# Column traversal order of the gate/up matmuls in two feed-forward stages (layer 0 first FFN, layer 1 second FFN)

A Trainium2 kernel in raw Bass, reviewed for correctness before it was run.

## The reference

~~~python
import jax, jax.numpy as jnp
from jax import lax
import numpy as np
D_MODEL = 1024
BATCH = 1
SEQ = 256
DEPTH = 2
ATT_HEADS = 4
D_ATT = D_MODEL // 2
ATT_DV = D_ATT // ATT_HEADS
ATT_DK = ATT_DV // 2
CC_CH = D_MODEL // 4
CC_GROUPS = 4
CC_K = 31
SC_CH = D_MODEL // 4
SC_K = 3
D_MIX = D_ATT + CC_CH + SC_CH
Q_COLS = ATT_HEADS * 2 * ATT_DK
K_COLS = ATT_HEADS * 2 * ATT_DK
V_COLS = ATT_HEADS * ATT_DV
CC_COLS = 2 * CC_CH
SC_COLS = 3 * SC_CH
D_IN = Q_COLS + K_COLS + V_COLS + CC_COLS + SC_COLS
D_FF = ((8 * D_MODEL // 3 + 255) // 256) * 256
MEM_LEN = 256
XA_HEADS = 4
XA_HD = D_MODEL // XA_HEADS
Q_BLOCK = 128
EPS = 1e-6
kernel_name = "hymba_style_diffattn_conformer_shortconv_hybrid"
def rms_norm(x, g):
    xf = x.astype(jnp.float32)
    y = xf * lax.rsqrt(jnp.mean(xf * xf, axis=-1, keepdims=True) + EPS)
    return (y * g.astype(jnp.float32)).astype(x.dtype)
def layer_norm(x, g, b):
    xf = x.astype(jnp.float32)
    mu = jnp.mean(xf, axis=-1, keepdims=True)
    var = jnp.mean(jnp.square(xf - mu), axis=-1, keepdims=True)
    y = (xf - mu) * lax.rsqrt(var + EPS)
    return (y * g.astype(jnp.float32) + b.astype(jnp.float32)).astype(x.dtype)
def swiglu(h, w_gate, w_up, w_down):
    return (jax.nn.silu(h @ w_gate) * (h @ w_up)) @ w_down
def causal_depthwise_conv(u, w):
    k_w, c = w.shape
    return lax.conv_general_dilated(
        u, w[:, None, :].astype(u.dtype), window_strides=(1,), padding=[(k_w - 1, 0)],
        dimension_numbers=("NWC", "WIO", "NWC"), feature_group_count=c)
def diff_attention(q, k, v, lam, slopes):
    b, t = q.shape[0], q.shape[1]
    n_blocks = t // Q_BLOCK
    kpos = jnp.arange(t)
    scale = ATT_DK ** -0.5
    def block(i):
        start = i * Q_BLOCK
        qb = lax.dynamic_slice_in_dim(q, start, Q_BLOCK, axis=1)
        s = jnp.einsum("bqhcd,bkhcd->bhcqk", qb, k).astype(jnp.float32) * scale
        dist = (start + jnp.arange(Q_BLOCK))[:, None] - kpos[None, :]
        bias = -slopes[:, None, None] * dist.astype(jnp.float32)[None]
        s = jnp.where((dist >= 0)[None, None, None], s + bias[None, :, None], -jnp.inf)
        p = jax.nn.softmax(s, axis=-1)
        a = p[:, :, 0] - lam * p[:, :, 1]
        return jnp.einsum("bhqk,bkhd->bqhd", a.astype(v.dtype), v)
    out = lax.map(block, jnp.arange(n_blocks))
    return jnp.moveaxis(out, 0, 1).reshape(b, t, ATT_HEADS, ATT_DV)
def setup_inputs(seed: int = 0) -> dict:
    key = jax.random.key(seed)
    ks = iter(jax.random.split(key, 40))
    def nrm(shape, scale):
        return jax.random.normal(next(ks), shape, jnp.float32) * scale
    def gain(shape):
        return 1.0 + nrm(shape, 0.02)
    L, D, F = DEPTH, D_MODEL, D_FF
    return {
        "x": nrm((BATCH, SEQ, D), 1.0),
        "mem": nrm((BATCH, MEM_LEN, D), 1.0),
        "ffn1_norm": gain((L, D)),
        "ffn1_w_gate": nrm((L, D, F), D ** -0.5),
        "ffn1_w_up": nrm((L, D, F), D ** -0.5),
        "ffn1_w_down": nrm((L, F, D), F ** -0.5),
        "mix_norm": gain((L, D)),
        "w_in": nrm((L, D, D_IN), D ** -0.5),
        "lam_q1": nrm((L, ATT_DK), 0.1),
        "lam_k1": nrm((L, ATT_DK), 0.1),
        "lam_q2": nrm((L, ATT_DK), 0.1),
        "lam_k2": nrm((L, ATT_DK), 0.1),
        "diff_subln": gain((L, ATT_DV)),
        "cc_dw": nrm((L, CC_K, CC_CH), CC_K ** -0.5),
        "cc_dw_b": nrm((L, CC_CH), 0.01),
        "cc_ln_g": gain((L, CC_CH)),
        "cc_ln_b": nrm((L, CC_CH), 0.01),
        "sc_dw": nrm((L, SC_K, SC_CH), SC_K ** -0.5),
        "w_out": nrm((L, D_MIX, D), D_MIX ** -0.5),
        "xa_norm": gain((L, D)),
        "mem_norm": gain((L, D)),
        "xa_wq": nrm((L, D, XA_HEADS * XA_HD), D ** -0.5),
        "xa_wkv": nrm((L, D, 2 * XA_HEADS * XA_HD), D ** -0.5),
        "xa_wo": nrm((L, XA_HEADS * XA_HD, D), D ** -0.5),
        "ffn2_norm": gain((L, D)),
        "ffn2_w_gate": nrm((L, D, F), D ** -0.5),
        "ffn2_w_up": nrm((L, D, F), D ** -0.5),
        "ffn2_w_down": nrm((L, F, D), F ** -0.5),
        "final_norm": gain((D,)),
    }
def reference(x, mem, ffn1_norm, ffn1_w_gate, ffn1_w_up, ffn1_w_down, mix_norm, w_in,
              lam_q1, lam_k1, lam_q2, lam_k2, diff_subln, cc_dw, cc_dw_b, cc_ln_g, cc_ln_b,
              sc_dw, w_out, xa_norm, mem_norm, xa_wq, xa_wkv, xa_wo, ffn2_norm, ffn2_w_gate,
              ffn2_w_up, ffn2_w_down, final_norm):
    b, t, _ = x.shape
    slopes = 2.0 ** (-8.0 * jnp.arange(1, ATT_HEADS + 1, dtype=jnp.float32) / ATT_HEADS)
    for l in range(DEPTH):
        x = x + 0.5 * swiglu(rms_norm(x, ffn1_norm[l]), ffn1_w_gate[l], ffn1_w_up[l], ffn1_w_down[l])
        z = rms_norm(x, mix_norm[l]) @ w_in[l]
        zq, zk, zv, zc, zs = jnp.split(
            z, np.cumsum([Q_COLS, K_COLS, V_COLS, CC_COLS])[:].tolist(), axis=-1)
        lam_init = 0.8 - 0.6 * float(np.exp(-0.3 * l))
        lam = (jnp.exp(jnp.sum(lam_q1[l].astype(jnp.float32) * lam_k1[l].astype(jnp.float32)))
               - jnp.exp(jnp.sum(lam_q2[l].astype(jnp.float32) * lam_k2[l].astype(jnp.float32)))
               + lam_init)
        q = zq.reshape(b, t, ATT_HEADS, 2, ATT_DK)
        k = zk.reshape(b, t, ATT_HEADS, 2, ATT_DK)
        v = zv.reshape(b, t, ATT_HEADS, ATT_DV)
        o_att = diff_attention(q, k, v, lam, slopes)
        o_att = (rms_norm(o_att, diff_subln[l]) * (1.0 - lam_init)).reshape(b, t, D_ATT)
        ca, cg = jnp.split(zc, 2, axis=-1)
        u = ca * jax.nn.sigmoid(cg)
        u = causal_depthwise_conv(u, cc_dw[l]) + cc_dw_b[l]
        o_cc = jax.nn.silu(layer_norm(u, cc_ln_g[l], cc_ln_b[l]))
        gb, gc, hs = jnp.split(zs, 3, axis=-1)
        o_sc = gb * causal_depthwise_conv(gc * hs, sc_dw[l])
        x = x + jnp.concatenate([o_att, o_cc, o_sc], axis=-1) @ w_out[l]
        hq = (rms_norm(x, xa_norm[l]) @ xa_wq[l]).reshape(b, t, XA_HEADS, XA_HD)
        kv = rms_norm(mem, mem_norm[l]) @ xa_wkv[l]
        mk, mv = jnp.split(kv.reshape(b, MEM_LEN, 2, XA_HEADS, XA_HD), 2, axis=2)
        mk, mv = mk[:, :, 0], mv[:, :, 0]
        s = jnp.einsum("bqhd,bmhd->bhqm", hq, mk).astype(jnp.float32) * (XA_HD ** -0.5)
        p = jax.nn.softmax(s, axis=-1).astype(mv.dtype)
        o = jnp.einsum("bhqm,bmhd->bqhd", p, mv).reshape(b, t, XA_HEADS * XA_HD)
        x = x + o @ xa_wo[l]
        x = x + 0.5 * swiglu(rms_norm(x, ffn2_norm[l]), ffn2_w_gate[l], ffn2_w_up[l], ffn2_w_down[l])
    return rms_norm(x, final_norm)
_drawn_inputs = setup_inputs
def setup_inputs(seed=0):
    import zlib
    import numpy as np
    out = dict(_drawn_inputs(seed))
    spreads = {}
    factors = {'ffn1_norm': 3.739,
     'lam_q1': 3.103,
     'lam_k2': 2.801,
     'diff_subln': 4.854,
     'cc_dw_b': 7.347,
     'cc_ln_g': 6.607,
     'cc_ln_b': 8.0,
     'xa_norm': 8.0,
     'mem_norm': 8.0,
     'ffn2_norm': 6.05,
     'final_norm': 2.745}
    for name, (base, spread) in spreads.items():
        noise = np.random.default_rng([zlib.crc32(name.encode()), seed]).standard_normal(out[name].shape)
        drawn = base * np.exp(spread * noise) if base else spread * noise
        out[name] = __import__('jax').numpy.asarray(drawn.astype(out[name].dtype))
    for name, factor in factors.items():
        out[name] = (out[name] * factor).astype(out[name].dtype)
    return out
~~~

## The kernel before

This version passed the check below.

Parts that the change does not touch are left out, as marked.

~~~python
from contextlib import ExitStack
import concourse.bass as bass
from concourse import mybir
F32 = mybir.dt.float32
F32R = mybir.dt.float32r
BF16 = mybir.dt.bfloat16
ALU = mybir.AluOpType
ACT = mybir.ActivationFunctionType
AX_X = mybir.AxisListType.X
P = 128
EPS = 1e-6
NORMS = ("ffn1_norm", "mix_norm", "xa_norm", "ffn2_norm", "mem_norm")
D, T, L, F = 1024, 256, 2, 2816
HEADS, DK, DV = 4, 64, 128
CC, KC, KS = 256, 31, 3
XH, XD = 4, 256
KD = D // P
TT = T // P
N = 512
CF = P
STEPS = F // CF
LAST = STEPS - 1
BLOCK = 2048
RING = 3 * BLOCK
LOADS = 16
SLOTS_H = 4
OUT_ORDER = (3, 2, 0, 1)
AHEAD = 0
PIECES = ((0, 4),)
FFN_BLOCKS = 3 * STEPS
MIDDLE = 11 + 8 + 4 + 4 + 4
NB = 2 * FFN_BLOCKS + MIDDLE
NIN, NKV, NOUT, NQ, NO = 13, 8, 4, 6, 4
X_PARTS = ((0, 1), (1, 2), (2, 4), (4, 6), (6, 8))
# ... lines 35 to 41 left out
def late_parts(l, f, c):
    if (l, f) != (0, 0) or c not in (2, 3):
        return ((0, 8),)
    return ((0, 2), (2, 4), (4, 8)) if c == 2 else ((0, 4), (4, 8))
def layer_blocks(l):
    def ffn(f):
        stage = f"ffn{f + 1}"
        for ks, c in head_order(4 * l + 3 * f):
            yield (stage, ("gu", c) + ks), 256 * (ks[1] - ks[0])
        for c in range(2, STEPS):
            for ks in late_parts(l, f, c):
                yield (stage, ("gu", c) + ks), 256 * (ks[1] - ks[0])
            if c % 2 and c < STEPS - 2:
                yield (stage, ("down", c - 3)), D
                yield (stage, ("down", c - 2)), D
        for c in range(STEPS - 4, STEPS - 2):
            yield (stage, ("down", c)), D
        yield (stage, ("last",)), 2 * D
    yield from ffn(0)
    for stage, n in (("in", NIN), ("kv", NKV), ("out", NOUT), ("q", NQ), ("o", NO)):
        for i in range(n):
            yield (stage, i), BLOCK // 2 if stage in ("in", "q") and i < 4 else BLOCK
    yield from ffn(1)
RING_BLOCKS = [((l,) + name, width) for l in range(L) for name, width in layer_blocks(l)]
INDEX = {name: i for i, (name, width) in enumerate(RING_BLOCKS)}
def ring_places():
    place, before, at = [], [], 0
    for i, (_, w) in enumerate(RING_BLOCKS):
        at = 0 if at + w > RING else at
        same = [j for j in range(i) if place[j] < at + w and at < place[j] + RING_BLOCKS[j][1]]
        place.append(at)
        before.append(max(same) + 1 if same else 0)
        at += w
    return place, before
PLACE, BEFORE = ring_places()
LINE = 64
SHIFT = 16
GROUP = 1024
RING_APART = RING + LINE * (RING // GROUP)
def last_stage(l, stage):
    return (l, stage) == (L - 1, "ffn2")
def by_twos(l, stage, c):
    return last_stage(l, stage) or c == 2 or (l, stage, c) == (0, "ffn1", 5)
def hi_is_shifted(name):
    l, stage, piece = name
    if stage in ("ffn1", "ffn2"):
        return not (last_stage(l, stage) or (piece[0] == "gu" and by_twos(l, stage, piece[1])))
    return stage in ("out", "o")
def lo_is_shifted(name):
    stage, piece = name[1], name[2]
    if stage in ("ffn1", "ffn2") and piece[0] == "gu":
        return True
    return hi_is_shifted(name) or stage == "q" or (stage == "kv" and piece < 4) or (stage == "in" and piece in (7, 8))
def movement(name, shifted):
    if name[1:] == ("in", 6):
        return 3 * SHIFT
    return SHIFT if shifted(name) else 0
def places(shifted):
    place = []
    for i, (name, w) in enumerate(RING_BLOCKS):
        place.append(PLACE[i] + LINE * (PLACE[i] // GROUP) + movement(name, shifted))
        for j in range(i):
            apart = PLACE[j] + RING_BLOCKS[j][1] <= PLACE[i] or PLACE[i] + w <= PLACE[j]
            assert not apart or place[j] + RING_BLOCKS[j][1] <= place[i] or place[i] + w <= place[j]
    return place
PLACE_HI, PLACE_LO = places(hi_is_shifted), places(lo_is_shifted)
TRANSFERS = [2 if (name[1] == "q" and name[2] >= 4) or (name[1] == "in" and name[2] in (7, 8)) or (
    name[1] == "kv" and name[2] < 4) else 1 for name, _ in RING_BLOCKS]
def landed(i):
    return 16 * sum(TRANSFERS[j] for j in range(i % LOADS, i + 1, LOADS))
A_PAIR = (1, 0, 2, 3)
A_CC, A_SC, A_ATT = 0, 2, 4
C_GAIN = 0
C_SUB = C_GAIN + 8 * len(NORMS)
C_CCW = C_SUB + 1
C_CCB = C_CCW + 2 * KC
C_LNG = C_CCB + 2
C_LNB = C_LNG + 2
C_SCW = C_LNB + 2
C_LAM = C_SCW + 2 * KS
C_INIT = C_LAM + 4 * DK
C_REST = C_INIT + 1
NPAR = C_REST + 1
K_ID = 0
K_MEAN = K_ID + P
K_DIST = K_MEAN + P
NCONST = K_DIST + TT * T
MASKED = 1e30
# ... lines 130 to 139 left out
def hymba_kernel(nc, x_d, mem_d, memT_d, w_d, par_d, const_d, fin_d, out_d):
    ctx = ExitStack()
    with ctx:
        def sb(name, shape, dt=F32):
            return ctx.enter_context(nc.sbuf_tensor(name, shape, dt))
        def sem(name):
            return ctx.enter_context(nc.semaphore(name))
        def overlay(first, second):
            with nc.sbuf_tensor(*first) as early:
                pass
            return early, ctx.enter_context(nc.sbuf_tensor(*second))
# ... lines 151 to 156 left out
        a = sb("a", [P, KD, 2, T], F32R)
        a_hi, a_lo = a[:, :, 0, :], a[:, :, 1, :]
        hT_hi = sb("hT_hi", [P, SLOTS_H, T], F32R)
        hT_lo = sb("hT_lo", [P, SLOTS_H, T], F32R)
# ... lines 161 to 249 left out
        GG = ctx.enter_context(nc.psum_tensor("G", [P, 4, N], F32))
        G = [GG[:, i, :] for i in range(4)]
        DD = ctx.enter_context(nc.psum_tensor("D", [P, 4, N], F32))
        DB = [DD[:, i, :] for i in range(4)]
# ... lines 254 to 307 left out
        conv_pe = signals("conv_pe", ["uT", "sT", "gbT", "mean", "var"])
        conv_act = signals("conv_act", ["sig", "uT", "gbc", "sT", "gbT", "sc0", "acchi", "schi", "sqhi", "std",
                                        "cchi"])
        conv_dve = signals("conv_dve", ["u", "gch", "sc", "acc", "acclo", "sq", "sclo", "sqlo", "norm", "cclo"])
        att_pe = signals("att_pe", "kT0 kT1 S0 S1 S2 aT0 pv0 aT1 pv1 aT2 pv2 oT0 oT1".split())
        att_act = signals("att_act", ("q0 q1 k kT v elam exp0 kv0 kv1 aT0 exp1 kv2 o0 sso0 kv3 aT1 exp2 on0 kv4 aT2 o1 kv5 "
                                      "oT0 oT1").split())
        att_dve = signals("att_dve", ("lam2 qlo0 qlo1 klo max0 biased1 max1 lam a0 kvlo0 kvlo1 max2 a1 kvlo2 a2 kvlo3 kvlo4 sso1 kvlo5 on1 "
                                      "oT0 oT1").split())
        att_pool = signals("att_pool", ["bias", "ro0", "ro1"])
        xa_pe = signals("xa_pe", "q0 S0 S1 pT0 pT1 pv0 S2 pv1 S3 pT2 pT3 pv2 pv3".split())
        xa_act = signals("xa_act", "hq0 hq1 exp0 exp1 hq2 pT0 hq3 pT1 oT0 oT1 exp2 exp3 pT2 pT3 oT2 oT3".split())
        xa_dve = signals("xa_dve", "hq0 hq1 max0 p0 max1 p1 pT0 hq2 hq3 pT1 oT0 max2 oT1 p2 max3 p3 pT2 pT3 oT2 oT3".split())
        SCALE = DK ** -0.5
        XSCALE = XD ** -0.5
        GROUPS = ((0, 0, 4), (1, 0, 2), (1, 2, 2))
        SLOPES = [2.0 ** (-8.0 * (h + 1) / HEADS) for h in range(HEADS)]
        def part(i):
            return slice(PLACE[i], PLACE[i] + RING_BLOCKS[i][1])
        def part_hi(i):
            return slice(PLACE_HI[i], PLACE_HI[i] + RING_BLOCKS[i][1])
        def part_lo(i):
            return slice(PLACE_LO[i], PLACE_LO[i] + RING_BLOCKS[i][1])
        def heads(l, stage):
            return [i for i, ((bl, bs, n), _) in enumerate(RING_BLOCKS)
                    if (bl, bs) == (l, stage) and (n in (0, 1, 2, 3) if stage in ("in", "q") else n[0] == "gu" and n[1] < 2)]
        def after_ffn(l, f):
            return heads(l, "in") if f == 0 else heads(l + 1, "ffn1") if l + 1 < L else []
        def last_of(l, stage):
            n = {"ffn1": ("last",), "ffn2": ("last",), "out": NOUT - 1, "o": NO - 1}[stage]
            return INDEX[l, stage, n]
        LAST_STAGES = ("ffn1", "out", "o", "ffn2")
        FACTORS = (0.5, 1.0, 1.0, 0.5)
        ENDS = ((0, 0, N), (0, N, D), (1, 0, N), (1, N, D))
        def gu_end(l, f, c):
            ks = head_parts(4 * l + 3 * f)[-1] if c < 2 else late_parts(l, f, c)[-1]
            return INDEX[l, f"ffn{f + 1}", ("gu", c) + ks] + 1
        def chunk(l, f, c):
            return 2 * STEPS * l + STEPS * f + c + 1
        def twos(l, f, c):
            return by_twos(l, f"ffn{f + 1}", c)
        def summed(l, f, c):
            stages = [(j // 2, j % 2) for j in range(2 * l + f + 1)]
            return sum(twos(*s, n) for s in stages for n in range(c + 1 if s == (l, f) else STEPS))
        def two_banks(l, f, c):
            return slice(0, 2) if last_stage(l, f"ffn{f + 1}") and c % 2 == 0 else slice(2, 4)
        def norms_by_token(q):
            return (0, 1, 2, None, None, 3, 4, None)[q] + 1
        def spread(q):
            return q % 4 in (0, 3)
        def gu_bank(l, f, c):
            return (c + sum(twos(l, f, n) for n in range(c))) % 4
        def banks_of(l, f, c):
            return (2, 3) if twos(l, f, c) else (gu_bank(l, f, c),)
        def banks_freed_by(l, f, c):
            return max(n for n in range(c) if set(banks_of(l, f, n)) & set(banks_of(l, f, c)))
        def gain(norm, k):
            c = C_GAIN + 8 * NORMS.index(norm) + k
            return par[:, c:c + 1]
        def col(c):
            return par[:, c:c + 1]
        def tok(t):
            return slice(t * P, (t + 1) * P)
        def first_x(k):
            return DB[k % 4][:, k // 4 * T:(k // 4 + 1) * T]
        STAT_BANKS = (DB[1], DB[1], DB[3], DB[1])
        def channels(d):
            return DB[d // 2][:, d % 2 * T:(d % 2 + 1) * T]
        STORED = ((0, 0, N), (0, N, D), (1, 0, N), (1, N, D))
        def x_columns(p):
            return slice(P * X_PARTS[p][0], P * X_PARTS[p][1])
        def x_landed(p):
            return 32 if p == 0 else 16
        def load_first_x(engine, t):
            engine.dma_start(x_rows[:, t, x_columns(0)], x_d[tok(t), x_columns(0)]).then_inc(s_x[0], 16)
        def load_x(engine, p):
            w = x_columns(p)
            engine.dma_start(x_rows[:, :, w], x_d[:, w].rearrange("(t p) n -> p t n", p=P)).then_inc(s_x[p], 16)
        def kv_banks(ch):
            return DB[2:4] if ch % 2 == 0 else G[0:2]
        K_BANKS = (DD[:, 2:4, :], GG[:, 0:2, :])
        def pair(bank):
            return bank[:, :].rearrange("p (k t) -> p k t", k=2)
        HQ = (GG[:, 0:2, :], GG[:, 2:4, :], DD[:, 0:2, :], DD[:, 2:4, :])
        XA_S = G
        XA_PT = (G[2], G[3], G[0], G[1])
        XA_O = G
        S_BANKS = (DD[:, 0:2, :], GG[:, 0:2, :], GG[:, 2:4, :])
        Q_BANKS = (GG[:, 2:4, :], GG[:, 0:2, :])
        AT, PV = DB[0], DB[1]
        MEAN, VAR = G[2], G[3]
        block = ctx.enter_context(nc.Block())
        @block.sync
        def _(sp):
            def source(i):
# ... lines 403 to 412 left out
                if stage[:3] != "ffn":
                    at = l * NB + FFN_BLOCKS + {"in": 0, "kv": 11, "out": 19, "q": 23, "o": 27}[stage]
                    at, start = (at + n, 0) if stage not in ("in", "q") else (
                        (at + n // 2, n % 2 * w) if n < 4 else (at + n - 2, 0))
                    return w_d[at:at + 1].rearrange("a p n -> p a n")[:, :, start:start + w]
# ... lines 418 to 429 left out
            def load(i):
# ... lines 431 to 433 left out
                if TRANSFERS[i] == 2:
                    to = w_raw[:, part(i)].rearrange("p (a k c) -> p a k c", a=2, k=4)
                    for a_ in range(2):
                        sp.dma_start(to[:, a_], src[a_]).then_inc(w_in[i % LOADS], 16)
                    return
                n = src.shape[1]
# ... lines 440 to 470 left out
            for i in (0, 1, 3):
                t, lo, hi = STORED[i]
                sp.wait_ge(s_fin[i], 1)
                sp.dma_start(out_d[tok(t), lo:hi], y[:, t, lo:hi]).then_inc(s_out, 16)
            sp.wait_ge(s_out, 2 * 16 * TT)
        @block.gpsimd
# ... lines 477 to 527 left out
        def _(act):
            A = nc.scalar.activation
# ... lines 530 to 558 left out
            def mean_squares(q):
                act.wait_ge(s_stat, norms_by_token(q) - 1)
                A(mean_sq[:, :], STAT_BANKS[q % 4][:, 0:TT], ACT.Copy).then_inc(s_ssq, 1)
            def copy_first_x(banks):
                act.wait_ge(s_alo, KD)
                for j in banks:
# ... lines 565 to 666 left out
            def mixer(l):
# ... lines 668 to 726 left out
                def exp(g):
                    t, _, n = GROUPS[g]
                    W = P * (t + 1)
# ... lines 730 to 873 left out
            def scaled(i):
                t, lo, hi = STORED[i]
                act.wait_ge(s_recip, t + 1)
                act.wait_ge(s_gained, t + 1)
                A(y[:, t, lo:hi], y[:, t, lo:hi], ACT.Copy, scale=rinv[:, t:t + 1]).then_inc(s_fin[i], 1)
            for p, (t, lo, hi) in enumerate(ENDS):
                act.drain()
# ... lines 881 to 891 left out
            t, lo, hi = STORED[2]
            act.dma_start(out_d[tok(t), lo:hi], y[:, t, lo:hi]).then_inc(s_out, 16)
        @block.vector
        def _(dve):
            V = nc.vector
# ... lines 897 to 1064 left out
            def mixer(l):
# ... lines 1066 to 1163 left out
                def scores(g):
                    t, h0, n = GROUPS[g]
                    W = P * (t + 1)
# ... lines 1167 to 1184 left out
                def combine(g):
                    t, h0, n = GROUPS[g]
                    W = P * (t + 1)
# ... lines 1188 to 1366 left out
            def gained_and_scaled(i):
                t, lo, hi = STORED[i]
                V.scalar_tensor_tensor(y[:, t, lo:hi], DB[2 * (lo // N) + t][:, :], rinv[:, t:t + 1], fing[:, lo:hi],
                                       ALU.mult, ALU.mult).then_inc(s_fin[i], 1)
            def scaled(i):
                t, lo, hi = STORED[i]
                V.tensor_scalar(y[:, t, lo:hi], y[:, t, lo:hi], rinv[:, t:t + 1], None, ALU.mult).then_inc(s_fin[i], 1)
            def inverse(t):
                dve.wait_ge(s_root, t + 1)
# ... lines 1376 to 1388 left out
        def _(pe):
            M = nc.tensor.matmul
            TR = nc.tensor.transpose
# ... lines 1392 to 1394 left out
            def high_weights_of(i):
                pe.wait_ge(s_hi, i)
                return w_hi[:, part_hi(i)]
            def product(out, hi, lo, whi, wlo, start, stop, between=None):
                M(out, hi, whi, start=start, stop=False)
                if between is not None:
                    between()
                M(out, hi, wlo, start=False, stop=False)
                return M(out, lo, whi, start=False, stop=stop)
            def begin_wide(l, stage, i, ahi, bank, cols):
                whi, wlo = weights(INDEX[l, stage, i])
                M(bank[:, 0:cols], ahi[:, 0, tok(0)], whi[:, 0:cols], start=True, stop=False)
                M(bank[:, 0:cols], ahi[:, 0, tok(0)], wlo[:, 0:cols], start=False, stop=False)
            def wide(l, stage, i, ahi, alo, banks, ks, cols=N, ready=None, between=None, at_end=None, begun=False):
                whi, wlo = weights(INDEX[l, stage, i])
                for n, k in enumerate(ks):
                    if n == 2 and between is not None:
                        between()
                    if ready is not None:
                        pe.wait_ge(s_alo, ready + k + 1)
                    for t in range(TT):
                        if begun and (k, t) == (0, 0):
                            M(banks[0][:, 0:cols], alo[:, 0, tok(0)], whi[:, 0:cols], start=False, stop=False)
                            continue
                        last = product(banks[t][:, 0:cols], ahi[:, k, tok(t)], alo[:, k, tok(t)],
                                       whi[:, n * cols:(n + 1) * cols], wlo[:, n * cols:(n + 1) * cols],
                                       k == 0, k == KD - 1, between=at_end if (k, t) == (ks[-1], TT - 1) else None)
                last.then_inc(s_blk, 1)
            def high_channel_products(d, hi, lo, whi, n, k, start):
                w = slice(n * D + d * P, n * D + (d + 1) * P)
                M(channels(d), whi[:, w], hi[:, k, :], start=start and d % 2 == 0, stop=False, skip_group_check=True)
                M(channels(d), whi[:, w], lo[:, k, :], start=False, stop=False, skip_group_check=True)
            def channel_products(d, hi, lo, whi, wlo, n, k, start, stop, begun=False):
                w = slice(n * D + d * P, n * D + (d + 1) * P)
                if not begun:
                    high_channel_products(d, hi, lo, whi, n, k, start)
                return M(channels(d), wlo[:, w], hi[:, k, :], start=False, stop=stop, skip_group_check=True)
            def first_down(l, stage, i, hi, lo, ks, between, begun=False):
                whi, wlo = weights(INDEX[l, stage, i])
                for d in range(KD):
                    if d == 4:
                        between()
                    for n, k in enumerate(ks):
                        last = channel_products(d, hi, lo, whi, wlo, n, k, n == 0, False, begun=begun and (d, n) == (0, 0))
                last.then_inc(s_blk, 1)
            def down(l, stage, i, hi, lo, ks, start, between=None, midway=None):
                whi, wlo = weights(INDEX[l, stage, i])
                for n, k in enumerate(ks):
                    if n == 1 and between is not None:
                        between()
                    for d in range(KD):
                        if (n, d) == (1, KD // 2) and midway is not None:
                            midway()
                        last = channel_products(d, hi, lo, whi, wlo, n, k, start and n == 0, False)
                last.then_inc(s_blk, 1)
            def last_down(q, hi, lo, ks):
                whi, wlo = weights(last_of(q // 4, LAST_STAGES[q % 4]))
                for d in range(KD):
                    for n, k in enumerate(ks):
                        last = channel_products(d, hi, lo, whi, wlo, n, k, False, n == 1)
                    if d in (1, 3, 5):
                        last.then_inc(s_bank, 1)
                last.then_inc(s_blk, 1)
            def token_products(c, t, hi, lo, whi, wlo, n, k, stop):
                w = slice(n * D + c * N, n * D + (c + 1) * N)
                M(DB[2 * c + t][:, :], hi[:, k, tok(t)], whi[:, w], start=False, stop=False, skip_group_check=True)
                M(DB[2 * c + t][:, :], hi[:, k, tok(t)], wlo[:, w], start=False, stop=False, skip_group_check=True)
                return M(DB[2 * c + t][:, :], lo[:, k, tok(t)], whi[:, w], start=False, stop=stop, skip_group_check=True)
            def token_down(l, stage, i, hi, lo, k):
                whi, wlo = weights(INDEX[l, stage, i])
                for c in range(2):
                    for t in range(TT):
                        last = token_products(c, t, hi, lo, whi, wlo, 0, k, False)
                last.then_inc(s_blk, 1)
            def residual_by_token():
                pe.wait_ge(s_spread, 2 * L - 1)
                for k in range(KD):
                    for t in range(TT):
                        M(DB[2 * (k // 4) + t][:, k % 4 * P:(k % 4 + 1) * P], x[:, k, tok(t)], ident,
                          start=k % 4 == 0, stop=False, is_transpose=True, skip_group_check=True)
            def first_x_transposes(ks):
                p = [p[0] for p in X_PARTS].index(ks[0])
# ... lines 1477 to 1481 left out
            def mean_squares(q):
                pe.wait_ge(s_chsum, q)
                for t in range(TT):
                    last = M(STAT_BANKS[q % 4][:, t:t + 1], channel_sum[:, tok(t)], ones[:, 0:1], start=t == 0, stop=True,
                             skip_group_check=True)
                last.then_inc(s_stat, 1)
            def spread_mean_squares(q):
                pe.wait_ge(s_chsum, q)
                M(DB[1][:, 0:T], mean_r[:, :], spread_sum[:, 0, :], start=True, stop=False)
                M(DB[1][:, 0:T], mean_r[:, :], spread_sum[:, 1, :], start=False, stop=True).then_inc(s_bc, 1)
            def first_blocks(l, q):
                for i in range(4):
                    if i == 3:
                        mean_squares(q)
                    wide(l, "in", i, a_hi, a_lo, G[0:2], range(2 * i, 2 * i + 2), ready=8 * q)
            def head_columns(src, whi, wlo, tiles, banks, ks, width, ready=None, between=None, low_first=False, low=None):
                def high_weights(ks=ks, first=ks[0]):
                    for k in ks:
                        if ready is not None:
                            pe.wait_ge(s_alo, ready + k + 1)
                        both = src[:, k, :, :].rearrange("p a t -> p (a t)")
                        for d in tiles:
                            at = (k - first) * width + d * P
                            last = M(banks[d], whi[:, at:at + P], both, start=k == 0 and not low_first,
                                     stop=k == KD - 1 and low_first, skip_group_check=low_first)
                    return last
                def low_weights(ks=ks, first=ks[0]):
                    for k in ks:
                        for d in tiles:
                            at = (k - first) * width + d * P
                            last = M(banks[d][:, T:], wlo[:, at:at + P], src[:, k, 0, :], start=k == 0 and low_first,
                                     stop=k == KD - 1 and not low_first, skip_group_check=low_first)
                    return last
                if low_first:
                    low_weights()
                    return high_weights()
                if len(ks) == KD:
                    high_weights(ks[:-1])
                    if between is not None:
                        between()
                    if low is not None:
                        pe.wait_ge(s_lo, low + 1)
                    low_weights(ks[:1])
                    high_weights(ks[-1:])
                    return low_weights(ks[1:])
                high_weights()
                return low_weights()
            def first_queries(l, q):
                for i in range(4):
                    if i == 3:
                        mean_squares(q)
                    whi, wlo = weights(INDEX[l, "q", i])
                    for h in range(2):
                        last = head_columns(a, whi, wlo, (2 * h, 2 * h + 1), G, range(2 * i, 2 * i + 2), N, ready=8 * q,
                                            low_first=h == 1)
                        if (i, h) == (3, 0):
                            last.then_inc(xa_pe.sem, xa_pe.one("q0"))
                    last.then_inc(s_blk, 1)
            def queries(l, h, between):
                whi, wlo = weights(INDEX[l, "q", 2 + h])
                head_columns(a, whi, wlo, (0, 1), (DB[0:2], DB[2:4])[h - 2], range(KD), T, between=between).then_inc(s_blk, 1)
            def gate_up_blocks(l, f, c):
                blocks = [n for (bl, stage, n), _ in RING_BLOCKS if (bl, stage) == (l, f"ffn{f + 1}") and n[0:2] == ("gu", c)]
                return [(INDEX[l, f"ffn{f + 1}", n],) + n[2:4] for n in blocks]
            def gate_up(l, f, c, ks, ready=None):
                for i, k0, k1 in gate_up_blocks(l, f, c):
                    if k0 <= ks[0] < k1:
                        whi, wlo = weights(i)
                        end = k1
                        first = k0
                for k in ks:
                    if ready is not None:
                        pe.wait_ge(s_alo, ready + k + 1)
                    for u in range(2):
                        out = G[gu_bank(l, f, c)][:, u * T:(u + 1) * T]
                        w = slice((2 * (k - first) + u) * P, (2 * (k - first) + u + 1) * P)
                        M(out, whi[:, w], a_hi[:, k, :], start=(k, u) == (0, 0), stop=False, skip_group_check=True)
                        M(out, whi[:, w], a_lo[:, k, :], start=False, stop=False, skip_group_check=True)
                        last = M(out, wlo[:, w], a_hi[:, k, :], start=False, stop=k == KD - 1, skip_group_check=True)
                if ks[-1] == end - 1:
                    last.then_inc(s_blk, 1)
            def high_and_low(l, f, c, ready=None, low_first=False):
                banks = G[two_banks(l, f, c)]
                whi, wlo = {}, {}
                def use(i, k0, k1):
                    hi, lo = weights(i)
                    for k in range(k0, k1):
                        for b in range(2):
                            w = slice((2 * (k - k0) + b) * P, (2 * (k - k0) + b + 1) * P)
                            whi[k, b], wlo[k, b] = hi[:, w], lo[:, w]
                def high_weights(ks):
                    for k in ks:
                        if ready is not None:
                            pe.wait_ge(s_alo, ready + k + 1)
                        both = a[:, k, :, :].rearrange("p a t -> p (a t)")
                        for b in range(2):
                            last = M(banks[b], whi[k, b], both, start=k == 0 and not low_first, stop=k == KD - 1 and low_first,
                                     skip_group_check=low_first)
                    return last
                def low_weights(ks):
                    for k in ks:
                        for b in range(2):
                            last = M(banks[b][:, T:], wlo[k, b], a[:, k, 0, :], start=k == 0 and low_first,
                                     stop=k == KD - 1 and not low_first, skip_group_check=low_first)
                    return last
                return use, high_weights, low_weights
            def gate_up_by_twos(l, f, c, low_first=False, middle=None):
                use, high_weights, low_weights = high_and_low(l, f, c, low_first=low_first)
                blocks = gate_up_blocks(l, f, c)
                if low_first:
                    use(*blocks[0])
                    low_weights(range(KD))
                    last = high_weights(range(KD))
                else:
                    for i, k0, k1 in blocks:
                        use(i, k0, k1)
                        for k in range(k0, min(k1, KD - 1)):
                            if k == 2 and middle is not None:
                                middle()
                            high_weights(range(k, k + 1))
                    low_weights(range(1))
                    high_weights(range(KD - 1, KD))
                    last = low_weights(range(1, KD))
                last.then_inc(s_blk, len(blocks))
            def head_by_twos(l, f, c, ks, ready, low_first):
                use, high_weights, low_weights = high_and_low(l, f, c, ready, low_first)
                for i, k0, k1 in gate_up_blocks(l, f, c):
                    if k0 <= ks[0] < k1:
                        use(i, k0, k1)
                        end = k1
                first, second = (low_weights, high_weights) if low_first else (high_weights, low_weights)
                first(ks)
                last = second(ks)
                if ks[-1] == end - 1:
                    last.then_inc(s_blk, 1)
            def first_gate_up():
# ... lines 1618 to 1621 left out
                for u in range(2):
                    M(out[u], whi[:, u * P:(u + 1) * P], a_hi[:, 0, :], start=u == 0, stop=False, skip_group_check=True)
                pe.wait_ge(s_lo, 1)
                for u in range(2):
                    M(out[u], wlo[:, u * P:(u + 1) * P], a_hi[:, 0, :], start=False, stop=False, skip_group_check=True)
                pe.wait_ge(s_alo, 1)
                for u in range(2):
                    last = M(out[u], whi[:, u * P:(u + 1) * P], a_lo[:, 0, :], start=False, stop=False,
                             skip_group_check=True)
                last.then_inc(s_blk, 1)
            def transpose_pairs(src, banks, signals_, names):
                for b, bank in enumerate(banks):
                    for i in range(2):
                        for t in range(TT):
# ... lines 1636 to 1638 left out
            def warm(n):
                for _ in range(n):
                    M(DB[3][:, 0:P], acc[:, 0, 0:P], acc[:, 0, 0:P], start=True, stop=True)
            def ffn(l, f):
                stage, q = f"ffn{f + 1}", 4 * l + 3 * f
# ... lines 1644 to 1659 left out
                elif last_stage(l, stage):
                    for k in range(0, KD, 2):
                        if k == 6:
                            spread_mean_squares(q)
                        head_by_twos(l, f, 0, range(k, k + 2), 8 * q, False)
                        head_by_twos(l, f, 1, range(k, k + 2), None, True)
                else:
                    for k in range(KD):
# ... lines 1668 to 1671 left out
                def rinv_broadcast():
                    pe.wait_ge(s_diag, 1)
                    pe.wait_ge(s_xcopy, 1)
                    M(DB[0][:, 0:T], mean_r[:, :], diag_hi, start=True, stop=False)
                    M(DB[0][:, 0:T], mean_r[:, :], diag_lo, start=False, stop=True).then_inc(s_bc, 1)
                if last_stage(l, stage):
                    rest_by_token(l, f)
# ... lines 1679 to 1703 left out
            def rest_by_token(l, f):
# ... lines 1705 to 1709 left out
                for c in range(2, STEPS):
                    pe.wait_ge(s_sum, summed(l, f, c - 2))
                    gate_up_by_twos(l, f, c, low_first=c % 2 == 1)
                    if c % 2 and c < STEPS - 2:
                        down_chunk(c - 3)
# ... lines 1715 to 1723 left out
            def mixer(l):
                first_blocks(l, 4 * l + 1)
                wide(l, "in", 4, a_hi, a_lo, G[2:4], range(4))
                pe.wait_ge(conv_dve.sem, conv_dve.at(l, "u"))
                transpose_pairs(lambda t, i: u_sb[:, t, i * P:(i + 1) * P], [DB[0]], conv_pe, ["uT"])
                if l == 0:
                    pe.wait_ge(s_mdiag, 1)
                    for t in range(TT):
                        last = M(DB[3][:, tok(t)], mean_w, std[:, tok(t)], start=True, stop=True)
                    last.then_inc(s_mbc, 1)
                wide(l, "in", 5, a_hi, a_lo, G[2:4], range(4, 8), at_end=lambda: begin_wide(l, "in", 6, a_hi, G[0], CC))
                wide(l, "in", 6, a_hi, a_lo, G[0:2], range(8), cols=CC, begun=True)
                pe.wait_ge(conv_act.sem, conv_act.at(l, "gbc"))
                def self_queries(ch):
# ... lines 1738 to 1744 left out
                pe.wait_ge(att_dve.sem, att_dve.at(l, "qlo0"))
                wide(l, "in", 9, a_hi, a_lo, G[2:4], range(4))
                wide(l, "in", 10, a_hi, a_lo, G[2:4], range(4, 8))
                pe.wait_ge(att_dve.sem, att_dve.at(l, "qlo1"))
                wide(l, "in", 11, a_hi, a_lo, G[0:2], range(4))
                pe.wait_ge(conv_act.sem, conv_act.at(l, "gbT"))
                pe.wait_ge(att_act.sem, att_act.at(l, "k"))
                transpose_pairs(lambda t, i: zqk[:, 1, t, i * P:(i + 1) * P], [DB[1], DB[2]], att_pe, ["kT0", "kT1"])
                wide(l, "in", 12, a_hi, a_lo, G[0:2], range(4, 8))
                PRODUCTS = ((qk_hi, qk_hi), (qk_hi, qk_lo), (qk_lo, qk_hi))
                def S(g):
                    t, h0, n = GROUPS[g]
                    W = P * (t + 1)
# ... lines 1758 to 1787 left out
                def moment(event, k, bank):
                    pe.wait_ge(conv_dve.sem, conv_dve.at(l, {"mean": "acclo", "var": "sqlo"}[event]))
                    M(bank[:, 0:T], mean_r[:, :], a_hi[:, k, :], start=True, stop=False)
                    M(bank[:, 0:T], mean_r[:, :], a_lo[:, k, :], start=False, stop=True
                      ).then_inc(conv_pe.sem, conv_pe.one(event))
                BETWEEN = {5: lambda: moment("mean", A_ATT, MEAN), 6: lambda: moment("var", A_ATT + 2, VAR)}
# ... lines 1794 to 1911 left out
def kernel(**inputs):
# ... lines 1913 to 1992 left out
    args = [nc.dram_tensor(k, v.shape, F32, kind="ExternalInput").ap() for k, v in arrays.items()]
    out = nc.dram_tensor("out_dram", (T, D), F32, kind="ExternalOutput").ap()
# ... lines 1995 to 1998 left out
~~~

## The change

For chunks 6 to 19 of the first FFN of layer 0 and the second FFN of layer 1, the gate/up matmuls walk their token columns in interleaved runs instead of straight ascending order. Two tables give each chunk its own number of parts and run length, and `in_lines` turns a flat column range into a `p z h x` pattern. The same pattern is applied to the moving activations and to the PSUM output, so every product should land at the address it had before. Weights, semaphores and the readers of the banks stay as they are.

~~~diff
--- before.py
+++ after.py
@@ -81,8 +81,12 @@
 def last_stage(l, stage):
     return (l, stage) == (L - 1, "ffn2")
 def by_twos(l, stage, c):
     return last_stage(l, stage) or c == 2 or (l, stage, c) == (0, "ffn1", 5)
+READ_ORDERS = {6: (2, 16), 7: (2, 8), 8: (2, 4), 9: (2, 2), 10: (4, 16), 11: (4, 8), 12: (8, 16), 13: (8, 8),
+               14: (2, 32), 15: (4, 32), 16: (16, 8), 17: (16, 4), 18: (32, 4), 19: (8, 4)}
+READ_ORDERS_PAIR = {6: (2, 16), 7: (2, 8), 8: (2, 4), 9: (2, 32), 10: (2, 64), 11: (4, 16), 12: (4, 32), 13: (4, 64),
+                    14: (8, 16), 15: (8, 32), 16: (16, 16), 17: (32, 8), 18: (16, 8), 19: (4, 8)}
 def hi_is_shifted(name):
     l, stage, piece = name
     if stage in ("ffn1", "ffn2"):
         return not (last_stage(l, stage) or (piece[0] == "gu" and by_twos(l, stage, piece[1])))
@@ -343,8 +347,14 @@
             ks = head_parts(4 * l + 3 * f)[-1] if c < 2 else late_parts(l, f, c)[-1]
             return INDEX[l, f"ffn{f + 1}", ("gu", c) + ks] + 1
         def chunk(l, f, c):
             return 2 * STEPS * l + STEPS * f + c + 1
+        def in_lines(columns, l, f, c):
+            orders = {(0, 0): READ_ORDERS, (1, 1): READ_ORDERS_PAIR}.get((l, f), {})
+            if c not in orders:
+                return columns
+            parts, run = orders[c]
+            return columns.rearrange("p (h z x) -> p z h x", h=parts, x=run)
         def twos(l, f, c):
             return by_twos(l, f"ffn{f + 1}", c)
         def summed(l, f, c):
             stages = [(j // 2, j % 2) for j in range(2 * l + f + 1)]
@@ -1551,14 +1561,15 @@
                         first = k0
                 for k in ks:
                     if ready is not None:
                         pe.wait_ge(s_alo, ready + k + 1)
+                    hi, lo = in_lines(a_hi[:, k, :], l, f, c), in_lines(a_lo[:, k, :], l, f, c)
                     for u in range(2):
-                        out = G[gu_bank(l, f, c)][:, u * T:(u + 1) * T]
+                        out = in_lines(G[gu_bank(l, f, c)][:, u * T:(u + 1) * T], l, f, c)
                         w = slice((2 * (k - first) + u) * P, (2 * (k - first) + u + 1) * P)
-                        M(out, whi[:, w], a_hi[:, k, :], start=(k, u) == (0, 0), stop=False, skip_group_check=True)
-                        M(out, whi[:, w], a_lo[:, k, :], start=False, stop=False, skip_group_check=True)
-                        last = M(out, wlo[:, w], a_hi[:, k, :], start=False, stop=k == KD - 1, skip_group_check=True)
+                        M(out, whi[:, w], hi, start=(k, u) == (0, 0), stop=False, skip_group_check=True)
+                        M(out, whi[:, w], lo, start=False, stop=False, skip_group_check=True)
+                        last = M(out, wlo[:, w], hi, start=False, stop=k == KD - 1, skip_group_check=True)
                 if ks[-1] == end - 1:
                     last.then_inc(s_blk, 1)
             def high_and_low(l, f, c, ready=None, low_first=False):
                 banks = G[two_banks(l, f, c)]
@@ -1572,11 +1583,12 @@
                 def high_weights(ks):
                     for k in ks:
                         if ready is not None:
                             pe.wait_ge(s_alo, ready + k + 1)
-                        both = a[:, k, :, :].rearrange("p a t -> p (a t)")
+                        both = in_lines(a[:, k, :, :].rearrange("p a t -> p (a t)"), l, f, c)
                         for b in range(2):
-                            last = M(banks[b], whi[k, b], both, start=k == 0 and not low_first, stop=k == KD - 1 and low_first,
+                            to = in_lines(banks[b], l, f, c)
+                            last = M(to, whi[k, b], both, start=k == 0 and not low_first, stop=k == KD - 1 and low_first,
                                      skip_group_check=low_first)
                     return last
                 def low_weights(ks):
                     for k in ks:
~~~

## The check

The check is the build for the chip, then a run in the instruction-level simulator with its race detector on. The run must end, and the outputs must be finite and agree with the reference within bounds. The ways it can end:

A. it passes
B. a data race: two accesses to the same memory (SBUF, PSUM or DRAM) that nothing orders, a PSUM bank conflict among them
C. a semaphore race: a wait that different increments can meet, or an increment or clear that is not ordered with a wait and can change what the wait sees
D. deadlock or hang: instructions wait on each other for ever, whether the build finds the cycle, the simulator stops, or the run times out
E. NaN or inf turns up in an output or on the way
F. wrong values: finite, but they differ from the reference by more than the check allows
G. a read of memory that was never written or still holds another tile's data, or an access out of bounds
H. the build refuses the kernel: no space, an operand or instruction that the hardware rules do not allow, or a check of the builder such as low-precision accumulation
I. the chip stops the program with an error

## The review, before the run

**Agreement between the moving order and the output order.** This is the largest risk, because a permutation on one side only would scramble tokens.
- In `gate_up`, `hi`, `lo` and `out` all pass through `in_lines` with the same `(l, f, c)`. All three are 256 columns wide.
- In `high_weights`, `both` and `to` are both 512 columns wide and take the same `(parts, run)`. Streamed column j therefore reads source column π(j) and writes destination column π(j).
- Addresses in the bank are unchanged, so ScalarE and VectorE readers need no change.
- Each PSUM element still receives its products in the same k and hi/lo order, so the sums should be bit-identical.

**Mixed orders in one bank.** `low_weights` is not permuted. It writes `banks[b][:, T:]` from `a[:, k, 0, :]` in natural order. Each matmul is consistent in itself, and accumulation is by address, so mixing permuted and natural matmuls is harmless. The permuted 512-column write still pairs column T+t with `a_lo` token t.

**Factorisation.**
- For 256 columns, `(2, 2)` gives z=64, `(2, 16)` gives z=8, and `(32, 4)`, `(16, 8)`, `(8, 16)` and `(4, 32)` give z=2. The rest also divide.
- For 512 columns, `(4, 64)`, `(8, 32)`, `(16, 16)` and `(32, 8)` give z=2. `(2, 4)` gives z=64 and `(4, 8)` gives z=16. All divide.
- `rearrange` infers z from `h` and `x`, as `pair` already infers `t`.

**Which path meets which table.**
- Stage (0, 0) uses `by_twos` only for c=2 and c=5, and neither is in `READ_ORDERS`. Chunks 6–19 therefore go through `gate_up` with 256 columns.
- Stage (1, 1) is `last_stage`, so every chunk goes through `high_and_low` with 512 columns.
- Chunks 0 to 5, 20 and 21 are in neither table, so `in_lines` returns the plain columns.

**Written bits and start flags.**
- In `gate_up`, `start=(k, u) == (0, 0)` clears the whole bank and writes half 0. Half 1 then overwrites because its bits are clear. The strided output covers exactly the same 256 columns.
- In the not-`low_first` case, the permuted first write covers all 512 columns before any `low_weights` matmul.
- In the `low_first` case, natural writes to `[T:]` start the bank. The permuted writes then overwrite the clear half and add to the other half. This is the same as before.
- The Trainium skill's PSUM page says a start clears the whole 2 KiB bank and that strided output sets bits only on the columns it addresses. Both fit.

**Group check.** `high_weights` with `low_first` false runs with the check on. The old group already mixed full-bank and half-bank outputs and passed. The new output has the same first and last address and stays in one bank.

**Operand rules.** This place deserves the least trust.
- The pattern becomes partition plus three free dimensions on a float32r matmul, for both the moving and the output side. Three free dimensions should fit the encoding.
- The innermost run has unit step and even length; the smallest is 2, at c=9. Moving and output shapes match, and the count stays at or below 512.
- Every run starts at an even fp32 column. By the skill's PSUM page a cacheline there is 8 bytes, so a run of 2 fills one.
- A stricter rule on float32r output patterns could refuse the build, but nothing in the code or pages indicates one.

**Ordering and races.**
- No wait or `then_inc` moved. `pe.wait_ge(s_alo, ready + k + 1)` still precedes the reads of `a`, and `last.then_inc(s_blk, 1)` still sits on the last matmul of the block.
- The `s_sum` waits still guard bank reuse. The byte sets read and written are identical, so any happens-before result carries over.
- Strided access may change durations, but the semaphores do not rely on durations.

**Names and scope.** `in_lines` sits beside `chunk` in the kernel body and is visible to the tensor block. The new locals `hi`, `lo` and `to` shadow nothing used later. Nothing new is allocated and no unwritten byte is read.

Chances: A 0.90, B 0.015, C 0.005, D 0.005, E 0.005, F 0.015, G 0.01, H 0.04, I 0.005.

Forecast: A

## The result

The version passed the check. It also gave the right result on a Trainium2 chip.

## Which parts matter

Each of these was run through the same check:

- the change without its part at lines 1555 to 1560 (from `for u in range(2):`) of the kernel before: passed the check
- the change without its part at lines 1576 to 1578 (from `both = a[:, k, :, :].rearrange("p a t -> p (a t)")`) of the kernel before: passed the check

## Why

**One order on both sides.** A matmul pairs streamed column j with output column j. The change therefore holds only if the moving operand and the output walk their columns in the same order.

In `gate_up`, `hi`, `lo` and `out` go through `in_lines` with one `(l, f, c)`, and all are 256 wide. In `high_weights`, `both` and `to` do so at 512 columns. With `(2, 16)` on 256 columns, column h·128 + z·16 + x is visited in the order z, h, x: 0–15, 128–143, 16–31 and so on. The source and destination walks agree, so each product lands at its old address and the readers of the banks need no change.

A slip here would be to permute `both` and leave `banks[b]` plain. If the build took the unlike shapes, values would land under the wrong tokens, finite and wrong. That one-sided version was not run.

**Two independent halves.** `READ_ORDERS` belongs to stage (0, 0), whose `by_twos` chunks are 2 and 5, so its chunks 6 to 19 go through `gate_up`; the dispatch itself stands in lines left out. `READ_ORDERS_PAIR` belongs to (1, 1), the last stage, whose chunks go through `high_and_low`.

The change without its `gate_up` part passed, and so did the change without its `high_weights` part. This fits the reading that neither half relies on the other.

**Mixed orders in one bank.** `low_weights` stays plain and writes `banks[b][:, T:]` from `a[:, k, 0, :]`. It shares a bank with permuted products. Accumulation goes by address, and each matmul agrees with itself, so the sum is right. The passing version contains this mixture.

**Start flags.** In `gate_up`, `start=(k, u) == (0, 0)` clears the bits of the whole bank, and the u = 1 half then overwrites where its bits are clear. In `high_weights` with `low_first` false, the first write covers all 512 columns before any low product. With `low_first`, the low products start the bank at `[:, T:]`; the permuted write then adds there and overwrites the other half. The Trainium skill's PSUM page says that a strided output sets bits only on the columns it addresses. The pattern names every column of its range once, so the covered set is the old one. An output pattern that skipped columns would leave old data in those that no other matmul of the group writes; this was not run.

**Factorisation.** Every product h·x divides its width. On 256 columns z runs from 2, as at chunk 12 with `(8, 16)`, to 64, at chunk 9 with `(2, 2)`. On 512 columns z runs from 2, as at chunk 13 with `(4, 64)`, to 64, at chunk 8 with `(2, 4)`. An entry whose product does not divide the width leaves no whole z; this was not run.

**Operand form.** The pattern has the partition and three free dimensions, with unit innermost step. The build accepted it for the float32r moving operand and for the F32 output in PSUM.

**Ordering.** Where `ready` is given, `pe.wait_ge(s_alo, ready + k + 1)` still comes before the reads of `a`. The increment of `s_blk` still sits on the same last matmul, and in `rest_by_token` `pe.wait_ge(s_sum, summed(l, f, c - 2))` still guards the banks; the waits for the first FFN stand in lines left out, which the change does not touch. The bytes touched in each chunk are unchanged, so the old ordering carries over.

**Not settled.** By the code, each element receives its products in the old order, so the sums should be bit-identical. The check compares within bounds and does not show that. No timing is given.

## On a chip

The version also gave the right result on a Trainium2 chip, so for that run the simulator's pass left no question of values open. Speed is open: the skill's PSUM page says a non-contiguous PSUM pattern slows matmuls significantly and that two consecutive fp32 values fill a cacheline, and no timing is shown.

## The review in hindsight

The forecast was right. The deciding step was "Streamed column j therefore reads source column π(j) and writes destination column π(j)", backed by the width check of each caller and by sorting the two stages onto their two paths. The step on mixed orders was also needed: it saw that `low_weights` stays plain and that accumulation by address makes this harmless.

One point was left looser than it had to be: "Three free dimensions should fit the encoding." The skill's SBUF page describes operands in a 4-D tensor layout of `step_elem`/`num_elem` pairs, with the partitions taken from dim 0. Three free dimensions therefore fit by the page, and the 0.04 on H could have been smaller. What remained was a possible stricter rule for the output patterns of float32r matmuls, which the accepted build closed.

The claim "the sums should be bit-identical" follows from the code, but no run above shows it.

## What to carry to other kernels

When a change reorders the columns of a matmul, check that the moving operand and the output get the same pattern at the same width, and that the pattern names each column of the old range exactly once. Here both held, and addresses, written bits and readers stayed as they were, even where plain and reordered matmuls accumulate in one bank. This says nothing of a PE transpose of 1- or 2-byte elements, whose stepped output can land at other addresses. Factor every table entry against the width of the path that really uses it, and check which stages reach which path. A strided PSUM output sets written bits only on the columns it addresses, so its coverage matters whenever a start flag is involved.
